# FFN input projection rebuilt as a seven-product block scheme, with SBUF rings merged and the second gate modulation moved to the tensor engine

A Trainium2 kernel in Tile, reviewed for correctness before it was run.

## The reference

~~~python
import math
import jax, jax.numpy as jnp
from jax import lax
import numpy as np
D_MODEL = 1024
BATCH = 1
SEQ = 512
DEPTH = 1
CHUNK = 64
Q_BLOCK = 128
SB_HEADS = 8
SB_HEAD_DIM = 64
SB_WIDTH = SB_HEADS * SB_HEAD_DIM
SSM_WIDTH = D_MODEL // 2
SSM_GROUP = 16
SSM_GROUPS = SSM_WIDTH // SSM_GROUP
SSM_STATE = 64
DT_MIN = 1e-3
DT_MAX = 1e-1
FFN_HIDDEN = ((8 * D_MODEL // 3 + 255) // 256) * 256
IN_SPLITS = (SB_WIDTH, 2 * SB_WIDTH, 3 * SB_WIDTH, 3 * SB_WIDTH + SSM_WIDTH,
             3 * SB_WIDTH + SSM_WIDTH + D_MODEL)
IN_COLS = 3 * SB_WIDTH + SSM_WIDTH + 2 * D_MODEL
N_MOD = 6
DEEPNORM_ALPHA = (2 * DEPTH) ** 0.25
DEEPNORM_BETA = (8 * DEPTH) ** -0.25
LN_EPS = 1e-5
kernel_name = "hybrid_sb_s5_deepnorm_adaln"
def _normalize(x):
    xf = x.astype(jnp.float32)
    mu = jnp.mean(xf, axis=-1, keepdims=True)
    var = jnp.mean(jnp.square(xf - mu), axis=-1, keepdims=True)
    return ((xf - mu) * lax.rsqrt(var + LN_EPS)).astype(x.dtype)
def _layer_norm(x, g, b):
    return _normalize(x) * g + b
def stick_breaking_attention(q, k, v):
    b, s, h, dh = q.shape
    nb = s // Q_BLOCK
    f32 = jnp.float32
    qb = q.astype(f32).reshape(b, nb, Q_BLOCK, h, dh).transpose(1, 0, 3, 2, 4)
    kt = k.astype(f32).transpose(0, 2, 1, 3)
    vt = v.astype(f32).transpose(0, 2, 1, 3)
    key_pos = jnp.arange(s, dtype=jnp.int32)
    scale = 1.0 / math.sqrt(dh)
    def one_block(args):
        q_blk, blk = args
        q_pos = blk * Q_BLOCK + jnp.arange(Q_BLOCK, dtype=jnp.int32)
        z = jnp.einsum('bhqd,bhkd->bhqk', q_blk, kt) * scale
        causal = key_pos[None, :] < q_pos[:, None]
        log_beta = jax.nn.log_sigmoid(z)
        log_one_minus = jnp.where(causal, log_beta - z, 0.0)
        after = lax.cumsum(log_one_minus, axis=3, reverse=True) - log_one_minus
        w = jnp.where(causal, jnp.exp(log_beta + after), 0.0)
        return jnp.einsum('bhqk,bhkd->bhqd', w, vt)
    out = lax.map(one_block, (qb, jnp.arange(nb, dtype=jnp.int32)))
    return out.transpose(1, 0, 3, 2, 4).reshape(b, s, h * dh).astype(v.dtype)
def s5_branch(u, a_re, a_im, log_dt, b_re, b_im, c_re, c_im, d_skip, w_glu, b_glu):
    f32 = jnp.float32
    c64 = jnp.complex64
    bsz, s, _ = u.shape
    n_chunks = s // CHUNK
    uf = u.astype(f32)
    lam = lax.complex(a_re.astype(f32), a_im.astype(f32))
    dt = jnp.exp(log_dt.astype(f32))[:, None]
    lam_dt = lam * dt
    lam_bar = jnp.exp(lam_dt)
    b_mat = lax.complex(b_re.astype(f32), b_im.astype(f32))
    b_bar = ((lam_bar - 1.0) / lam)[..., None] * b_mat
    c_mat = lax.complex(c_re.astype(f32), c_im.astype(f32))
    steps = jnp.arange(1, CHUNK + 1, dtype=f32)
    powers = jnp.exp(lam_dt[None] * steps[:, None, None].astype(c64))
    a_seq = jnp.broadcast_to(lam_bar[None, None], (CHUNK, bsz, SSM_GROUPS, SSM_STATE))
    u_chunks = uf.reshape(bsz, n_chunks, CHUNK, SSM_GROUPS, SSM_GROUP).transpose(1, 2, 0, 3, 4)
    def combine(left, right):
        a_l, b_l = left
        a_r, b_r = right
        return a_r * a_l, a_r * b_l + b_r
    def step(state, u_c):
        bu = jnp.einsum('gpc,lbgc->lbgp', b_bar, u_c.astype(c64))
        _, h_loc = lax.associative_scan(combine, (a_seq, bu), axis=0)
        h = h_loc + powers[:, None] * state[None]
        y = jnp.einsum('gcp,lbgp->lbgc', c_mat, h).real
        return h[-1], y
    state0 = jnp.zeros((bsz, SSM_GROUPS, SSM_STATE), c64)
    _, ys = lax.scan(step, state0, u_chunks)
    y = ys.transpose(2, 0, 1, 3, 4).reshape(bsz, s, SSM_WIDTH)
    y = y + d_skip.astype(f32) * uf
    y = jax.nn.gelu(y)
    y = y * jax.nn.sigmoid(y @ w_glu.astype(f32) + b_glu.astype(f32))
    return y.astype(u.dtype)
def token_mixer(h, w_in, w_sb_up, a_re, a_im, log_dt, b_re, b_im, c_re, c_im,
                d_skip, w_glu, b_glu, w_ssm_up, w_out):
    bsz, s, _ = h.shape
    proj = h @ w_in
    q, k, v, u, g_sb, g_ssm = jnp.split(proj, IN_SPLITS, axis=-1)
    shp = (bsz, s, SB_HEADS, SB_HEAD_DIM)
    y_sb = stick_breaking_attention(q.reshape(shp), k.reshape(shp), v.reshape(shp)) @ w_sb_up
    y_ssm = s5_branch(u, a_re, a_im, log_dt, b_re, b_im, c_re, c_im,
                      d_skip, w_glu, b_glu) @ w_ssm_up
    merged = jax.nn.sigmoid(g_sb) * y_sb + jax.nn.sigmoid(g_ssm) * y_ssm
    return merged @ w_out
def swiglu_ffn(h, w_ffn_in, w_ffn_out):
    gate, up = jnp.split(h @ w_ffn_in, 2, axis=-1)
    return (jax.nn.silu(gate) * up) @ w_ffn_out
def setup_inputs(seed: int = 0) -> dict:
    key = jax.random.key(seed)
    ks = jax.random.split(key, 32)
    f32 = jnp.float32
    def nrm(k, shape, scale):
        return jax.random.normal(k, shape, f32) * scale
    G, P, Cg = SSM_GROUPS, SSM_STATE, SSM_GROUP
    n = jnp.arange(P, dtype=f32)
    return {
        "x": nrm(ks[0], (BATCH, SEQ, D_MODEL), 1.0),
        "c": nrm(ks[1], (BATCH, D_MODEL), 1.0),
        "w_ada": nrm(ks[2], (DEPTH, D_MODEL, N_MOD * D_MODEL), 0.5 * D_MODEL ** -0.5),
        "b_ada": nrm(ks[3], (DEPTH, N_MOD * D_MODEL), 0.02),
        "w_in": nrm(ks[4], (DEPTH, D_MODEL, IN_COLS), D_MODEL ** -0.5),
        "w_sb_up": nrm(ks[5], (DEPTH, SB_WIDTH, D_MODEL), SB_WIDTH ** -0.5),
        "ssm_a_re": -0.5 + nrm(ks[6], (DEPTH, G, P), 0.01),
        "ssm_a_im": math.pi * n + nrm(ks[7], (DEPTH, G, P), 0.01),
        "ssm_log_dt": jax.random.uniform(ks[8], (DEPTH, G), f32,
                                         math.log(DT_MIN), math.log(DT_MAX)),
        "ssm_b_re": nrm(ks[9], (DEPTH, G, P, Cg), (2 * Cg) ** -0.5),
        "ssm_b_im": nrm(ks[10], (DEPTH, G, P, Cg), (2 * Cg) ** -0.5),
        "ssm_c_re": nrm(ks[11], (DEPTH, G, Cg, P), P ** -0.5),
        "ssm_c_im": nrm(ks[12], (DEPTH, G, Cg, P), P ** -0.5),
        "ssm_d": 1.0 + nrm(ks[13], (DEPTH, SSM_WIDTH), 0.1),
        "w_glu": nrm(ks[14], (DEPTH, SSM_WIDTH, SSM_WIDTH), SSM_WIDTH ** -0.5),
        "b_glu": nrm(ks[15], (DEPTH, SSM_WIDTH), 0.02),
        "w_ssm_up": nrm(ks[16], (DEPTH, SSM_WIDTH, D_MODEL), SSM_WIDTH ** -0.5),
        "w_out": nrm(ks[17], (DEPTH, D_MODEL, D_MODEL), D_MODEL ** -0.5 * DEEPNORM_BETA),
        "ln1_g": 1.0 + nrm(ks[18], (DEPTH, D_MODEL), 0.02),
        "ln1_b": nrm(ks[19], (DEPTH, D_MODEL), 0.02),
        "w_ffn_in": nrm(ks[20], (DEPTH, D_MODEL, 2 * FFN_HIDDEN), D_MODEL ** -0.5),
        "w_ffn_out": nrm(ks[21], (DEPTH, FFN_HIDDEN, D_MODEL), FFN_HIDDEN ** -0.5 * DEEPNORM_BETA),
        "ln2_g": 1.0 + nrm(ks[22], (DEPTH, D_MODEL), 0.02),
        "ln2_b": nrm(ks[23], (DEPTH, D_MODEL), 0.02),
    }
def reference(x, c, w_ada, b_ada, w_in, w_sb_up, ssm_a_re, ssm_a_im, ssm_log_dt,
              ssm_b_re, ssm_b_im, ssm_c_re, ssm_c_im, ssm_d, w_glu, b_glu,
              w_ssm_up, w_out, ln1_g, ln1_b, w_ffn_in, w_ffn_out, ln2_g, ln2_b):
    c_act = jax.nn.silu(c)
    for l in range(DEPTH):
        mod = c_act @ w_ada[l] + b_ada[l]
        sh_m, sc_m, g_m, sh_f, sc_f, g_f = [m[:, None, :] for m in jnp.split(mod, N_MOD, axis=-1)]
        h = _normalize(x) * (1.0 + sc_m) + sh_m
        y = token_mixer(h, w_in[l], w_sb_up[l], ssm_a_re[l], ssm_a_im[l], ssm_log_dt[l],
                        ssm_b_re[l], ssm_b_im[l], ssm_c_re[l], ssm_c_im[l], ssm_d[l],
                        w_glu[l], b_glu[l], w_ssm_up[l], w_out[l])
        x = _layer_norm(DEEPNORM_ALPHA * x + (1.0 + g_m) * y, ln1_g[l], ln1_b[l])
        h = _normalize(x) * (1.0 + sc_f) + sh_f
        y = swiglu_ffn(h, w_ffn_in[l], w_ffn_out[l])
        x = _layer_norm(DEEPNORM_ALPHA * x + (1.0 + g_f) * y, ln2_g[l], ln2_b[l])
    return x
_first_inputs = setup_inputs
def setup_inputs(seed=0):
    import zlib
    import numpy as np
    out = dict(_first_inputs(seed))
    spreads = {}
    factors = {'b_ada': 3.236,
     'ssm_a_re': 64.0,
     'ssm_a_im': 43.608,
     'ssm_log_dt': 47.528,
     'ssm_b_re': 61.256,
     'ssm_b_im': 61.48,
     'ssm_c_re': 58.856,
     'ssm_c_im': 58.608,
     'ssm_d': 4.351,
     'b_glu': 24.702,
     'ln1_g': 8.007,
     'ln1_b': 7.846,
     'ln2_g': 7.895,
     'ln2_b': 8.189}
    for name, (base, spread) in spreads.items():
        noise = np.random.default_rng([zlib.crc32(name.encode()), seed]).standard_normal(out[name].shape)
        drawn = base * np.exp(spread * noise) if base else spread * noise
        out[name] = __import__('jax').numpy.asarray(drawn.astype(out[name].dtype))
    for name, factor in factors.items():
        out[name] = (out[name] * factor).astype(out[name].dtype)
    return out
_narrow_inputs = setup_inputs
def setup_inputs(seed=0):
    out = dict(_narrow_inputs(seed))
    wider = {'ln1_g': 3.26, 'ln1_b': 3.26, 'ln2_g': 3.16, 'ln2_b': 3.16}
    for name, times in wider.items():
        mean = out[name].mean()
        out[name] = (mean + times * (out[name] - mean)).astype(out[name].dtype)
    return out
_drawn_inputs = setup_inputs
def setup_inputs(seed=0):
    import zlib
    import numpy as np
    out = dict(_drawn_inputs(seed))
    spreads = {}
    factors = {}
    for name, (base, spread) in spreads.items():
        noise = np.random.default_rng([zlib.crc32(name.encode()), seed]).standard_normal(out[name].shape)
        drawn = base * np.exp(spread * noise) if base else spread * noise
        out[name] = __import__('jax').numpy.asarray(drawn.astype(out[name].dtype))
    for name, factor in factors.items():
        out[name] = (out[name] * factor).astype(out[name].dtype)
    return out
~~~

## The kernel before

This version passed the check below.

Parts that the change does not touch are left out, as marked.

~~~python
import math
from collections import deque
from contextlib import ExitStack, contextmanager
import numpy as np
import concourse.bacc as bacc
import concourse.bass as bass
import concourse.tile as tile
from concourse import mybir
from concourse.bass_utils import run_bass_kernel_spmd
from concourse.masks import make_identity
F32 = mybir.dt.float32
F32R = mybir.dt.float32r
I32 = mybir.dt.int32
AF = mybir.ActivationFunctionType
ALU = mybir.AluOpType
P = 128
S = 512
D = 1024
KC = D // P
NT = S // P
T = 4
NQ = 16
FH = 2816
NF = FH // P
ALPHA = 2.0 ** 0.25
EPS = 1e-5
BIG = 1e30
MAGIC = 1.5 * 2.0 ** 23
def _parts(x, bits):
    out = []
    for b in bits:
        m = 2.0 ** (b - 1 - math.floor(math.log2(abs(x))))
        out.append(math.floor(x * m) / m)
        x -= out[-1]
    return out + [float(np.float32(x))]
C1, C2, C3 = _parts(2 * math.pi, (8, 10))
C23 = float(np.float32(2 * math.pi - C1))
LN2A, LN2B = _parts(math.log(2.0), (14,))
NS = 56
NRAW = 3
NHI = 4
LATER = {**{("gate", i): 1 for i in range(9, 16)}, **{("up", i): 1 for i in range(4)}, ("out", 0): 1}
GPRE = 8
KEEP = 4
CUT = 3
PL = 5
TAIL = 256
ENG, FENG = "VGVVVGVGGGGVVGGG", "GGGVGGGG"
XE, BE, ME, HE = "GVGG", "VVVV", "VVAVAAAV", "GGVGGGVV"
LAST = 6
FIRST = 4
class Slots:
    def __init__(self, things):
        self.free = deque(things)
    def get(self):
        return self.free.popleft()
    def put(self, *things):
        self.free.extend(things)
def _build(tc, I, out):
    nc = tc.nc
    V, G = nc.vector, nc.gpsimd
    tt, ts, stt = V.tensor_tensor, V.tensor_scalar, V.scalar_tensor_tensor
    act, acopy = nc.scalar.activation, nc.scalar.copy
    cnt = [0]
    def nm(s):
        cnt[0] += 1
        return f"{s}_{cnt[0]}"
    names = ["first", "feed", "ssm", "qkv", "later", "attn", "gates", "mix", "ffn"]
    streams = {n: 100000 * (i + 1) for i, n in enumerate(names)}
    @contextmanager
    def prio(name):
        old = tc.cur_priority
        tc.cur_priority = streams[name]
        yield
        streams[name] = tc.cur_priority
        tc.cur_priority = old
    sig, lns = [], []
    @contextmanager
    def after(instrs):
        with ExitStack() as st:
            for i in instrs:
                st.enter_context(tc.issue_after(i.ins))
            yield
    def exp_table(instrs):
        with after(instrs):
            return nc.scalar.preload_act_table_set("natural_log_exp_and_others")
    const = tc.alloc_tile_pool(name="const", bufs=1)
    wp = tc.alloc_tile_pool(name="wp", bufs=2)
    psp = tc.alloc_tile_pool(name="psp", bufs=1, space=bass.MemoryType.PSUM)
    def ct(shape, s, dt=F32):
        return const.tile(shape, dt, tag=s, name=s)
    hbuf = [ct([P, KC, S], f"h{i}", F32R) for i in range(2)]
    hpairs = [[h[:, k, :] for h in hbuf] for k in range(KC)]
    places = deque(range(NS))
    tiles = {}
    def get(dt=F32):
        i = places.popleft()
        ap = const.tile([P, 512], dt, tag=f"s{i}", name=nm(f"s{i}"))
        tiles[id(ap)] = (i, ap)
        return ap
    def put(*aps):
        for ap in aps:
            places.append(tiles.pop(id(ap))[0])
    banks = [psp.tile([P, 512], F32, tag=f"b{i}", name=f"b{i}") for i in range(8)]
    def load(o, i):
        return tc.keep_in_program_order(nc.sync.dma_start(out=o, in_=i))
    def mm(o, lhsT, rhs, start, stop, **kw):
        return nc.tensor.matmul(o, lhsT, rhs, start=start, stop=stop, skip_group_check=True, **kw)
    def mm3(o, a, b, start, stop):
        r = mm(o, a[0], b[0], start, False)
        mm(o, a[0], b[1], False, False)
        mm(o, a[1], b[0], False, stop)
        return r
    def sub(dst, a, b, eng=V):
        return eng.tensor_tensor(dst, a, b, ALU.subtract)
    def split(x, n=512, eng=V, keep=False):
        h, l = get(F32R), get(F32R)
        acopy(h[:, :n], x[:, :n])
        sub(l[:, :n], x[:, :n], h[:, :n], eng)
        if not keep:
            put(x)
        return h, l
    def unit(view, a, b, eng=V):
        with prio("feed"):
            raw = wp.tile([P, D], F32, tag="raw", name=nm("raw"), bufs=NRAW)
            load(raw.rearrange("p (a b) -> p a b", a=a), view)
            hi = wp.tile([P, D], F32R, tag="whi", name=nm("whi"), bufs=NHI)
            lo = wp.tile([P, D], F32R, tag="wlo", name=nm("wlo"), bufs=NHI)
            acopy(hi, raw)
            sub(lo, raw, hi, eng)
        return hi.rearrange("p (a b) -> p a b", a=a), lo.rearrange("p (a b) -> p a b", a=a)
    def slot_unit(view, a, b, eng=V):
        raw = wp.tile([P, D], F32, tag="raw", name=nm("raw"), bufs=NRAW)
        load(raw.rearrange("p (a b) -> p a b", a=a), view)
        return [split(raw[:, h * 512:(h + 1) * 512], 512, eng, keep=True) for h in range(2)]
    def bc(ap, shape, axes):
        for a in axes:
            ap = ap.unsqueeze(a)
        return ap.to_broadcast(shape)
    rows128 = lambda ap: ap.rearrange("(k p) n -> p k n", p=P)
    w_in, w_glu, w_up, w_sb = rows128(I["w_in"]), rows128(I["w_glu"]), rows128(I["w_ssm_up"]), rows128(I["w_sb_up"])
    w_o, w_f, w_d, w_ada = rows128(I["w_out"]), rows128(I["w_ffn_in"]), rows128(I["w_ffn_out"]), rows128(I["w_ada"])
    cv = ct([P, KC], "cv")
    bfm = ct([P, 48], "bfm")
    xs = [[get(), get()] for _ in range(NT)]
    with prio("first"):
        for i in range(NT):
            for j in range(2):
                load(xs[i][j], I["x"][i * P:(i + 1) * P, j * 512:(j + 1) * 512])
            if i == 1:
                load(cv, I["c_t"])
                load(bfm, I["b_ada_t"])
    nc.scalar.preload_act_table_set("natural_log_exp_and_others")
    ident = ct([P, P], "ident")
# ... lines 155 to 158 left out
    V.memset(cst[:, 0:1], 1.0)
    V.memset(cst[:, 1:2], EPS)
    V.memset(cst[:, 2:3], math.pi / 2)
    V.memset(cst[:, 3:4], -math.pi / 2)
    V.memset(cst[:, 4:5], 0.0)
    one_c, eps_c, hpi_c, nhpi_c, zero_c = (cst[:, i:i + 1] for i in range(5))
    ca = ct([P, KC], "ca")
    caz = ct([P, KC, 32], "caz")
    V.memset(caz, 0.0)
    act(ca, cv, AF.Exp, scale=-1.0)
    V.tensor_scalar_add(ca, ca, 1.0)
    V.reciprocal(ca, ca)
    V.tensor_mul(ca, ca, cv)
    V.tensor_copy(caz[:, :, 0:1], ca.unsqueeze(2))
    for j in (1, 4):
        V.tensor_scalar_add(bfm[:, j * 8:j * 8 + 8], bfm[:, j * 8:j * 8 + 8], 1.0)
    bview = bfm.rearrange("p (j k) -> p j k", j=6)
    def ada_acc(dst, src, n, init=None):
        m = D // n
        for k in range(KC):
            if k % m == 0:
                raw = wp.tile([P, D], F32, tag="ra", name=nm("ra"), bufs=2).rearrange("p (k n) -> p k n", k=m)
                load(raw, src[:, k:k + m, :])
            r_ = raw[:, k % m, :]
            if k == 0 and init is None:
                ts(dst, r_, ca[:, 0:1], None, ALU.mult)
            else:
                stt(dst, r_, ca[:, k:k + 1], init if k == 0 else dst, ALU.mult, ALU.add)
    def ada_gate(j, i, dst):
        col = j * D + i * 256
        G.memset(dst, 0.0)
        load(dst[0:1, :], I["b_ada"][0:1, col:col + 256])
        ada_acc(dst, w_ada[:, :, col:col + 256], 256, dst)
    def bcast(name):
        g = []
        for i in range(2):
            x_ = get()
            load(x_, I[name][0:1, i * 512:(i + 1) * 512].partition_broadcast(P))
            g.append(x_)
        return g
    def norm_stats(halves, pre=()):
        st = wp.tile([P, 4, 6], F32, tag="st", name=nm("st"), bufs=4)
        mv = wp.tile([P, 4], F32, tag="mv", name=nm("mv"), bufs=8)
        for i, x in enumerate(halves):
            V.bn_stats(st[:, i, :], x)
        V.bn_aggr(mv[:, 0:2], st[:, 0:len(halves)].rearrange("p a b -> p (a b)"))
        with after(pre):
            act(mv[:, 2:3], mv[:, 1:2], AF.Ln, bias=eps_c)
            lns.append(act(mv[:, 2:3], mv[:, 2:3], AF.Exp, scale=-0.5))
        stt(mv[:, 3:4], mv[:, 0:1], -1.0, mv[:, 2:3], ALU.mult, ALU.mult)
        return mv[:, 0:1], mv[:, 2:3], mv[:, 3:4]
    def cols(slot, widths):
        o, r = 0, []
        for w in widths:
            r.append(slot[:, o:o + w])
            o += w
        assert o <= 512
        return r
    with prio("first"):
        spar_, sbc_ = get(), [get(), get()]
        spar = spar_[:, 0:64]
        stats = [norm_stats(x) for x in xs]
        for j in range(2):
            for i in range(NT):
                mu, rstd, nmr = stats[i]
                if j:
                    act(xs[i][j], xs[i][j], AF.Identity, bias=nmr, scale=rstd)
                else:
                    ts(xs[i][j], xs[i][j], mu, rstd, ALU.subtract, ALU.mult)
        pu, pq = banks[0:4], banks[4:6]
        hT = hpairs
    mods = {}
    ws_ = {}
    def prep(kc):
        with prio("first"):
            if kc < 2 or kc % 2 == 0:
# ... lines 235 to 237 left out
                for m in range(2):
                    for k in range(0, KC, kk):
                        raw = wp.tile([P, D], F32, tag=("whi", "wlo")[m], name=nm("wa"), bufs=NHI)
                        raws[k, m] = raw.rearrange("p (k n) -> p k n", n=n * P)
                for k in range(0, KC, step := kk // 2 if n == 1 else kk):
                    for m in range(2):
                        k1 = k - k % kk
                        load(raws[k1, m][:, k - k1:k - k1 + step], w_ada[:, k:k + step, m * D + kc * P:m * D + (kc + n) * P])
                pa = banks[6]
                nk = KC * n // 2
                for k in range(nk):
                    for g in range(4):
                        k_ = k if n == 2 else (g % 2) * nk + k
                        r = k_ % kk
                        mm(pa[32 * g:32 * g + 32, 0:P], caz[:, k_, :], raws[k_ - r, g // 2][:, r, g % n * P:g % n * P + P],
                           k == 0, k == nk - 1, tile_position=(0, 32 * g))
                ac = get()
                acopy(ac[:, 0:P], pa[:, 0:P])
                pt = banks[6][:, 256:256 + P]
                nc.tensor.transpose(pt[:, 0:P], ac[:, 0:P], ident)
# ... lines 258 to 303 left out
    def rounded(e, n, x, by, less=0.0):
        e.tensor_scalar(n, x, by, less, ALU.mult, ALU.subtract)
        e.tensor_scalar(n, n, MAGIC, MAGIC, ALU.add, ALU.subtract)
    def reduce_angle(e, p_, n, parts, less=0.125):
        rounded(e, n, p_, 1.0 / (2 * math.pi), less)
        for c in parts:
            e.scalar_tensor_tensor(p_, n, -c, p_, ALU.mult, ALU.add)
    def exp_f32(e, dst, x, n, ni):
        e.tensor_scalar(x, x, 200.0, -200.0, ALU.min, ALU.max)
        rounded(e, n, x, 1.0 / math.log(2.0))
# ... lines 314 to 323 left out
    sins = []
    def sincos(sn, cs, a):
        for o, b in ((sn, nhpi_c), (cs, zero_c)):
            act(o, a, AF.Abs, bias=b)
# ... lines 328 to 333 left out
    with prio("ssm"):
# ... lines 335 to 403 left out
        tt(t4, lim[:, :, 5:9], cib, ALU.mult)
        tt(wbr, wbr, t4, ALU.subtract)
        tt(wbi, lre[:, :, 5:9], cib, ALU.mult)
        tt(t4, lim[:, :, 5:9], crb, ALU.mult)
        tt(wbi, wbi, t4, ALU.add)
    fcnt = [0]
    def fbank():
        fcnt[0] += 1
        return banks[6 + fcnt[0] % 2]
    def fm_one(view, h, K=KC, o=None, eng=V):
        w = unit(view, K, P, eng) if K == KC else view
        o = fbank() if o is None else o
        for kc in range(K):
            mm3(o, [x[:, kc, :] for x in w], h[kc], kc == 0, kc == K - 1)
        return o
    qT, kT, vT = ([get() for _ in range(4)] for _ in range(3))
    gm_acc, sf_acc = [], []
    gpre = [get() for _ in range(GPRE)]
    gs, gb = [], []
    def evac_q(p_, i, dst, scale):
        with prio("feed"):
            act(dst[i], p_, AF.Copy, scale=scale)
    U = [get() for _ in range(4)]
    with prio("first"):
        for l in range(T):
            for s in range(4):
                src = pu[l][:, s * P:(s + 1) * P].rearrange("p (q c) -> p q c", q=4)
                dst = U[s].rearrange("p (q l c) -> p q l c", q=4, l=T)[:, :, l, :]
                acopy(dst, src) if s % 2 else V.tensor_copy(dst, src)
    for m in range(2):
        evac_q(pq[m], m, qT, 0.125)
    bk = Slots(banks[0:6])
    sA, sB = slice(0, 64), slice(64, 128)
    def cmul_part(dst, x, y, z, w, op, nl, eng=V):
        a_, b_ = get(), get()
        a, b = (x_[:, :64 * nl].rearrange("p (q l c) -> p q l c", q=4, l=nl) for x_ in (a_, b_))
        eng.tensor_tensor(a, x, y, ALU.mult)
        eng.tensor_tensor(b, z, w, ALU.mult)
        eng.tensor_tensor(dst[sA][..., 0, :], a[sA], b[sA], op)
        eng.tensor_tensor(dst[sB][..., 1, :], a[sB], b[sB], op)
        put(a_, b_)
    def ssm_slice(s):
        q4 = slice(4 * s, 4 * s + 4)
        sn, cs = tabs[s]
        shb = [P, 4, T, 16]
        bl_ = [get(), get()]
# ... lines 450 to 453 left out
        br_, bi_ = bc(b_re[:, q4], shb, [2]), bc(b_im[:, q4], shb, [2])
        cmul_part(bl[0], wr_, br_, wi_, bi_, ALU.subtract, T)
        cmul_part(bl[1], wr_, bi_, wi_, br_, ALU.add, T)
        LT = []
        for i in range(2):
            pt = bk.get()
            for q in range(4):
                nc.tensor.transpose(pt[:, q * P:(q + 1) * P], bl[i][:, q].rearrange("p l g c -> p (l g c)"), ident)
            LT.append(get())
            acopy(LT[i], pt)
            bk.put(pt)
        pt = bk.get()
        for q in range(4):
            nc.tensor.transpose(pt[:, q * P:(q + 1) * P], U[s][:, q * P:(q + 1) * P], ident)
        UT = get()
        acopy(UT, pt)
        bk.put(pt)
        put(U[s])
        shc = [P, 4, 5, 16]
        ce = []
        for i in range(2):
            x_ = wp.tile([P, 640], F32, tag="ce", name=nm("ce"), bufs=2)
            G.memset(x_, 0.0)
            ce.append(x_.rearrange("p (q l g c) -> p q l g c", q=4, l=5, g=2))
        l5 = [bc(x[:, q4, 0:5], shc, [3]) for x in (lre, lim, nre, nim)]
        cr_, ci_ = bc(c_re[:, q4], shc, [2]), bc(c_im[:, q4], shc, [2])
        cmul_part(ce[0], l5[0], cr_, l5[1], ci_, ALU.subtract, 5, G)
        cmul_part(ce[1], l5[3], cr_, l5[2], ci_, ALU.add, 5, G)
        pd = bk.get()
        bb = [get(), get()]
        for i in range(2):
            acopy(bb[i].rearrange("p (q l c) -> p q l c", q=4, l=T),
                  bc(bl[i][:, :, T - 1].rearrange("p q g c -> p q (g c)"), [P, 4, T, 32], [2]))
        put(*bl_)
        for q in range(4):
            for i in range(2):
                mm(pd[:, q * P:(q + 1) * P], bb[i][:, q * P:(q + 1) * P],
                   ce[i][:, q, 0:T].rearrange("p l g c -> p (l g c)"), i == 0 and q == 0, i == 1)
        put(*bb)
        Dm = get()
        G.memset(Dm, 0.0)
        D3 = as4(Dm)
        for l in range(T):
            rows = slice(32 * l, 32 * l + 32)
            acopy(D3[rows, :, 32 * l:P], as4(pd)[rows, :, 0:P - 32 * l])
        bk.put(pd)
        for q in range(4):
            stt(D3[:, q, :], ident, dsk[:, 4 * s + q:4 * s + q + 1], D3[:, q, :], ALU.mult, ALU.add)
        Sre, Sim = bk.get(), bk.get()
        for q in range(4):
            qs = slice(q * P, (q + 1) * P)
            mm(Sre[:, qs], LT[0][:, qs], UT[:, qs], q == 0, True)
            mm(Sim[:, qs], LT[1][:, qs], UT[:, qs], q == 0, True)
        put(*LT)
        rt = get()
        acopy(as4(rt), bc(mg[:, q4, 4], [P, 4, P], [2]))
        V.memset(as4(rt)[:, :, 0:1], 0.0)
        b1, b2, b3, b4 = (get() for _ in range(4))
        g1, g2, g3, g4 = b1, b2, b3, b4
        tt(g1, Sre, cs, ALU.mult)
        tt(g2, Sim, sn, ALU.mult)
        tt(g1, g1, g2, ALU.add)
        tt(g3, Sim, cs, ALU.mult)
        tt(g4, Sre, sn, ALU.mult)
        tt(g3, g3, g4, ALU.subtract)
        bk.put(Sre, Sim)
        V.tensor_tensor_scan(g2, rt, g1, 0.0, ALU.mult, ALU.add)
# ... lines 521 to 523 left out
        V.memset(as4(xi)[:, :, 0:1], 0.0)
        tt(g1, g2, cs, ALU.mult)
        tt(g3, g4, sn, ALU.mult)
        tt(as4(xr)[:, :, 1:P], as4(g1)[:, :, 0:P - 1], as4(g3)[:, :, 0:P - 1], ALU.subtract)
        tt(g1, g2, sn, ALU.mult)
        tt(g3, g4, cs, ALU.mult)
        tt(as4(xi)[:, :, 1:P], as4(g1)[:, :, 0:P - 1], as4(g3)[:, :, 0:P - 1], ALU.add)
        put(rt, b1, b2, b3, b4, sn, cs)
        py = bk.get()
        for q in range(4):
            qs = slice(q * P, (q + 1) * P)
            mm(py[:, qs], xr[:, qs], ce[0][:, q, 1:5].rearrange("p l g c -> p (l g c)"), q == 0, False)
            mm(py[:, qs], xi[:, qs], ce[1][:, q, 1:5].rearrange("p l g c -> p (l g c)"), False, False)
            mm(py[:, qs], UT[:, qs], Dm[:, qs], False, True)
        put(xr, xi, UT, Dm)
        y_ = get()
        acopy(y_.rearrange("p (l q c) -> p l q c", l=T, q=4), py.rearrange("p (q l c) -> p l q c", q=4, l=T))
        bk.put(py)
        return y_
    def qk_tile(i):
        o = fm_one(w_in[:, :, 256 + P * i:256 + P + P * i], hT, eng=G)
        if i < 2:
            evac_q(o, 2 + i, qT, 0.125)
# ... lines 547 to 583 left out
    HALVES = [(0, [(384, [(0, 0, 256), (1, 256, 128)])]),
              (256, [(512, [(0, 0, 256), (1, 256, 256)]), (384, [(2, 0, 256), (3, 256, 128)])])]
    HEAD = slice(0, 64), slice(64, 128)
    attnT = []
    last_exp = []
    def half_head(a, q_, k_, kl, vs, at, q0, layout, Z):
# ... lines 590 to 603 left out
        L = []
# ... lines 605 to 624 left out
        W = []
# ... lines 626 to 655 left out
    for hp in range(4):
# ... lines 657 to 674 left out
        for a in range(2):
            with prio("attn"):
                for i, (q0, layout) in enumerate(HALVES):
                    half_head(a, q_, k_, kl, vs, at, q0, layout, banks[3 * a + i:3 * a + 1 + 2 * i])
            for g in range(2):
                i = 4 * hp + 2 * a + g
                with prio("gates"):
                    gate_tile(i, G)
                later(("gate", i))
        put(*q_, *k_, kl, *vs)
        with prio("attn"):
            attnT.append(split(at))
    bk = Slots(banks)
    yT, gelus = [], []
    with prio("mix"):
        for y_ in ys:
            with after(last_exp[-6:]):
                gelus.append(act(y_, y_, AF.Gelu_apprx_tanh))
            pt = bk.get()
            for l in range(T):
                nc.tensor.transpose(pt[:, l * P:(l + 1) * P], y_[:, l * P:(l + 1) * P], ident)
            x_ = get()
            acopy(x_.rearrange("p (j l) -> p l j", l=T), pt.rearrange("p (l j) -> p l j", l=T))
            bk.put(pt)
            put(y_)
            yT.append(x_)
    def sigmoid(o, i, **kw):
        with after(gelus + crit):
            sig.append(act(o, i, AF.Sigmoid, **kw))
    bglu = ct([P, 4], "bglu")
    crit = []
    with prio("mix"):
        l1g, l1b = bcast("ln1_g"), bcast("ln1_b")
        load(bglu, I["b_glu_t"])
        yS = [split(y, keep=True) for y in yT]
        yG = []
        for m in range(4):
            if m % 2 == 0:
                w = unit(glu_w[m // 2], 4, 256)
            o = bk.get()
            fm_one([x[:, :, m % 2 * P:(m % 2 + 1) * P] for x in w], yS, 4, o)
            g = get()
            sigmoid(g, o, bias=bglu[:, m:m + 1])
            bk.put(o)
            tt(g, g, yT[m], ALU.mult)
            yG.append(split(g))
            later(("glu", m))
        crit = sig[-1:]
# ... lines 723 to 725 left out
        for i in range(4):
            w = unit(up_w[i][0], 4, 256)
            for m in range(2):
                g = gs[2 * i + m]
                sigmoid(g, g)
                o = bk.get()
                fm_one([x[:, :, m * P:(m + 1) * P] for x in w], yG, 4, o)
                tt(g, o, g, ALU.mult)
                bk.put(o)
            w = unit(up_w[i][1], 4, 256)
            for m in range(2):
                g, g2 = gb[2 * i + m], gs[2 * i + m]
                sigmoid(g, g)
                o = bk.get()
                fm_one([x[:, :, m * P:(m + 1) * P] for x in w], attnT, 4, o)
                tt(g, o, g, ALU.mult)
                bk.put(o)
                tt(g, g, g2, ALU.add)
                put(g2)
                mg2.append(split(g))
            later(("up", i))
        for x in yG + attnT:
            put(*x)
    h2 = hpairs
    x1 = []
    with prio("mix"):
        sf = []
        gmx = [get(), get()]
        pg = [bk.get(), bk.get()]
        for i in range(2):
            mm(pg[i], ones, gm_acc[i], True, True)
            act(gmx[i], pg[i], AF.Identity, bias=one_c)
        bk.put(*pg)
        put(*gm_acc)
        pre = exp_table(sig)
        def proj(blocks):
            for i in blocks:
                po[i] = [bk.get(), bk.get()]
                xr[i] = [get(), get()]
                for h in range(2):
                    load(xr[i][h], I["x"][i * P:(i + 1) * P, h * 512:(h + 1) * 512])
                G.tensor_scalar(xr[i][1], xr[i][1], ALPHA, None, ALU.mult)
            for k in range(KC):
                view, eng = w_o[:, k:k + 1, :], (V, G)[ENG[k + 8 * (blocks[0] // 2)] == "G"]
                if k >= KEEP:
                    wo[k] = [[x[:, 0, h * 512:(h + 1) * 512] for x in w] for w in [unit(view, 1, D, eng)] for h in range(2)]
# ... lines 772 to 775 left out
            for ks, bs in [([k], blocks) for k in range(cut)] + [(range(cut, KC), [i]) for i in blocks]:
                for i in bs:
                    for k in ks:
                        for h in range(2):
                            mm3(po[i][h], [a[:, i * P:(i + 1) * P] for a in mg2[k]], wo[k][h], k == 0, k == KC - 1)
        po, xr, wo = {}, {}, {}
        def ln1_block(i):
            tk = slice(i * P, (i + 1) * P)
            z = []
            for h in range(2):
                p_ = po[i][h]
                z_ = get()
                tt(z_, p_, gmx[h], ALU.mult)
                bk.put(p_)
                if h:
                    (V, G)[XE[i] == "G"].tensor_tensor(z_, xr[i][h], z_, ALU.add)
                else:
                    stt(z_, xr[i][h], ALPHA, z_, ALU.mult, ALU.add)
                put(xr[i][h])
                z.append(z_)
            mu, rstd, nmr = norm_stats(z, [pre])
            act(z[1], z[1], AF.Identity, bias=nmr, scale=rstd)
            tt(z[1], z[1], l1g[1], ALU.mult)
            (V, G)[BE[i] == "G"].tensor_tensor(z[1], z[1], l1b[1], ALU.add)
            stt(z[0], z[0], mu, l1g[0], ALU.subtract, ALU.mult)
            stt(z[0], z[0], rstd, l1b[0], ALU.mult, ALU.add)
            x1.append(z)
            mu, rstd, nmr = norm_stats(z, [pre])
            for h in range(2):
                n1 = get()
                if h:
                    act(n1, z[h], AF.Identity, bias=nmr, scale=rstd)
                else:
                    ts(n1, z[h], rstd, nmr, ALU.mult, ALU.add)
                tp = bk.get()
                for k in range(4):
                    nc.tensor.transpose(tp[:, k * P:(k + 1) * P], n1[:, k * P:(k + 1) * P], ident)
                for k in range(4):
                    kc = 4 * h + k
                    ks = slice(k * P, (k + 1) * P)
                    if ME[2 * i + h] == "V":
                        ts(n1[:, ks], tp[:, ks], sfx[:, 1, kc:kc + 1], sfx[:, 0, kc:kc + 1], ALU.mult, ALU.add)
                    else:
                        act(n1[:, ks], tp[:, ks], AF.Identity, bias=sfx[:, 0, kc:kc + 1], scale=sfx[:, 1, kc:kc + 1])
                bk.put(tp)
                src = n1.rearrange("p (k n) -> p k n", k=4)
                hi, lo = (x[:, 4 * h:4 * h + 4, tk] for x in hbuf)
                acopy(hi, src)
                sub(lo, src, hi, (V, G)[HE[2 * i + h] == "G"])
                put(n1)
        proj([0, 1])
        ps = bk.get()
        for j in range(16):
            mm(ps[:, j:j + 1], sf_acc[j // 4][:, j % 4 * P:j % 4 * P + P], ones[:, 0:1], j == 0, True)
        sfx = ct([P, 2, KC], "sfx")
        tt(sfx, ps[:, 0:16].rearrange("p (j k) -> p j k", j=2), bview[:, 3:5, :], ALU.add)
        bk.put(ps)
        put(*sf_acc)
        proj([2, 3])
        for x in mg2:
            put(*x)
        for k in range(KEEP):
            for x in wo[k]:
                put(*x)
        for i in range(NT):
            with prio(("first", "feed")[i // 2]):
                ln1_block(i)
        put(*l1g, *l1b)
    with prio("ffn"):
        first, wx = [], []
        for i in range(FIRST):
            for c in (0, FH):
                view = w_f[:, :, c + P * i:c + P * i + P]
                if len(first) < NHI:
                    w = unit(view, KC, P, (V, G)[FENG[len(first)] == "G"])
                    w = [[x[:, k, :] for x in w] for k in range(KC)]
                else:
                    pair = slot_unit(view, KC, P, (V, G)[FENG[len(first)] == "G"])
                    wx += pair
                    w = [[x[:, k % 4 * P:k % 4 * P + P] for x in pair[k // 4]] for k in range(KC)]
                first.append(w)
        part = [get() for _ in range(FIRST)]
        for n0 in (0, 256):
            ts_ = slice(n0, n0 + 256)
            for i in range(FIRST):
                o = bk.get()
                for c in range(2):
                    for kc in range(KC):
                        mm3(o[:, 256 * c:256 * c + 256], first[2 * i + c][kc], [x[:, ts_] for x in h2[kc]],
                            kc == 0 and c == 0, kc == KC - 1)
                g = part[i][:, ts_]
                with after(lns[-1:]):
                    last_silu = act(g, o[:, 0:256], AF.Silu)
                tt(g, o[:, 256:512], g, ALU.mult)
                bk.put(o)
        acts = [split(g) for g in part]
        for x in wx:
            put(*x)
        for i in range(FIRST, NF):
            if i == 6:
                gfx = gmx
                for j in range(4):
                    ada_gate(5, j, gfx[j // 2][:, j % 2 * 256:j % 2 * 256 + 256])
            if i == 12:
                for j in range(2):
                    p_ = bk.get()
                    mm(p_, ones, gfx[j], True, True)
                    act(gfx[j], p_, AF.Identity, bias=one_c)
                    bk.put(p_)
            og, ou = bk.get(), bk.get()
            fm_one(w_f[:, :, P * i:P * i + P], h2, o=og)
            fm_one(w_f[:, :, FH + P * i:FH + P * i + P], h2, o=ou)
            g = get()
            last_silu = act(g, og, AF.Silu)
            tt(g, ou, g, ALU.mult)
            bk.put(og, ou)
            acts.append(split(g))
        with after([last_silu]):
            for m in range(NT):
                for h in range(2):
                    act(x1[m][h], x1[m][h], AF.Copy, scale=ALPHA)
        pf = [[bk.get(), bk.get()] for i in range(NT)]
        for kc in range(NF - LAST):
            w = unit(w_d[:, kc:kc + 1, :], 1, D)
            for m in range(NT):
                for h in range(2):
                    mm3(pf[m][h], [a[:, m * P:(m + 1) * P] for a in acts[kc]],
                        [x[:, 0, h * 512:(h + 1) * 512] for x in w], kc == 0, False)
            put(*acts[kc])
        l2g, l2b = bcast("ln2_g"), bcast("ln2_b")
        order, ws = [], {}
        for kc in range(NF - LAST, NF):
            view = w_d[:, kc:kc + 1, :]
            if kc < NF - NHI:
                ws[kc] = slot_unit(view, 1, D)
                order.append(kc)
            else:
                w = unit(view, 1, D)
                ws[kc] = [[x[:, 0, h * 512:(h + 1) * 512] for x in w] for h in range(2)]
                order.insert(kc - NF + NHI if kc < NF - 1 else LAST, kc)
        pre = exp_table([last_silu])
        zl, tail = get(), slice(512 - TAIL, 512)
        tt(zl[:, tail], pf[NT - 1][1][:, tail], gfx[1][:, tail], ALU.mult)
        tt(zl[:, tail], zl[:, tail], x1[NT - 1][1][:, tail], ALU.add)
        for m in range(NT):
            end = m == NT - 1
            z = [get(), zl if end else get()]
            pieces = [(0, 0, 512)] + ([(1, 0, 512 - TAIL), (1, 512 - TAIL, TAIL)] if end else [(1, 0, 512)])
            for h, c0, n in pieces:
                p_ = (pf[0][0] if c0 else pf[m][h])[:, c0:c0 + n]
                for kc in order:
                    mm3(p_, [a[:, m * P:(m + 1) * P] for a in acts[kc]],
                        [x[:, c0:c0 + n] for x in ws[kc][h]], c0 > 0 and kc == order[0], kc == order[-1])
            for h, c0, n in pieces:
                z_, p_ = z[h][:, c0:c0 + n], (pf[0][0] if c0 else pf[m][h])[:, c0:c0 + n]
                if c0:
                    tt(p_, p_, gfx[h][:, c0:c0 + n], ALU.mult)
                    tt(z_, p_, z_, ALU.add)
                else:
                    tt(z_, p_, gfx[h][:, c0:c0 + n], ALU.mult)
                    tt(z_, z_, x1[m][h][:, c0:c0 + n], ALU.add)
            mu, rstd, nmr = norm_stats([z[h][:, c0:c0 + n] for h, c0, n in pieces], [pre])
            if not end:
                for h in range(2):
                    act(z[h], z[h], AF.Identity, bias=nmr, scale=rstd)
                    tt(z[h], z[h], l2g[h], ALU.mult)
                    G.tensor_tensor(z[h], z[h], l2b[h], ALU.add)
                    load(out[m * P:(m + 1) * P, h * 512:(h + 1) * 512], z[h])
            else:
                for h, c0, c1 in ((0, 0, 128), (1, 0, 512), (0, 128, 512)):
                    z_, g_, b_ = (x[h][:, c0:c1] for x in (z, l2g, l2b))
                    if c0 == 0 and h == 0:
                        act(z_, z_, AF.Identity, bias=nmr, scale=rstd)
                        G.tensor_tensor(z_, z_, g_, ALU.mult)
                        G.tensor_tensor(z_, z_, b_, ALU.add)
                    else:
                        stt(z_, z_, mu, g_, ALU.subtract, ALU.mult)
                        stt(z_, z_, rstd, b_, ALU.mult, ALU.add)
                        (load if h else nc.scalar.dma_start)(out[m * P:(m + 1) * P, h * 512:(h + 1) * 512], z[h])
    psp.release()
    wp.release()
    const.release()
def _arrays(inputs):
    g = {k: np.asarray(v) for k, v in inputs.items()}
    c = np.ascontiguousarray
    pairs = lambda a: a.reshape(NQ, 2, 64, *a.shape[2:]).transpose(1, 2, 0, *range(3, a.ndim + 1)).reshape(P, NQ, *a.shape[2:])
    a_re, a_im = pairs(g["ssm_a_re"][0]), pairs(g["ssm_a_im"][0])
    ldt = pairs(np.broadcast_to(g["ssm_log_dt"][0][:, None], (32, 64)))
    dsk = np.tile(g["ssm_d"][0].reshape(NQ, 32).T, (T, 1))
    bc = [pairs(g["ssm_b_re"][0]), pairs(g["ssm_b_im"][0]),
          pairs(g["ssm_c_re"][0].transpose(0, 2, 1)), pairs(g["ssm_c_im"][0].transpose(0, 2, 1))]
    return {
        "x": c(g["x"][0]),
        "c_t": c(g["c"][0].reshape(KC, P).T),
        "w_ada": c(g["w_ada"][0]),
        "b_ada": c(g["b_ada"]),
        "b_ada_t": c(g["b_ada"][0].reshape(48, P).T),
        "w_in": c(g["w_in"][0]),
        "w_sb_up": c(g["w_sb_up"][0]),
# ... lines 975 to 987 left out
def kernel(**inputs):
    arrays = _arrays(inputs)
    nc = bacc.Bacc("TRN2", target_bir_lowering=False, num_devices=1)
    I = {n: nc.dram_tensor(n, a.shape, mybir.dt.from_np(a.dtype), kind="ExternalInput").ap() for n, a in arrays.items()}
    out = nc.dram_tensor("out", (S, D), F32, kind="ExternalOutput").ap()
    with tile.TileContext(nc, schedule_with_timeline_sim=True) as tc:
        _build(tc, I, out)
    r = run_bass_kernel_spmd(nc, [arrays], core_ids=[0])
    return r.results[0]["out"].reshape(1, S, D)
~~~

## The change

The change cuts tensor-engine work in the FFN input projection. Each group of two gate tiles and two up tiles is treated as a 2x2 block product over halves of K and halves of the tokens, and is computed with seven block products in Winograd's form instead of eight. The combined activations are built once from the fp32 transposed tiles that `ln1_block` now keeps in `hf`, and the combined weights are built per group with `plus`. To make room, the `ra` and `ce` buffers join an eight-deep `raw` ring and the slot pool shrinks to 53. The last gate modulation uses zero-padded `caz` columns on the tensor engine instead of vector accumulation.

~~~diff
--- before.py
+++ after.py
@@ -35,21 +35,22 @@
     return out + [float(np.float32(x))]
 C1, C2, C3 = _parts(2 * math.pi, (8, 10))
 C23 = float(np.float32(2 * math.pi - C1))
 LN2A, LN2B = _parts(math.log(2.0), (14,))
-NS = 56
-NRAW = 3
+NS = 53
+NRAW = 8
 NHI = 4
 LATER = {**{("gate", i): 1 for i in range(9, 16)}, **{("up", i): 1 for i in range(4)}, ("out", 0): 1}
 GPRE = 8
 KEEP = 4
 CUT = 3
 PL = 5
 TAIL = 256
-ENG, FENG = "VGVVVGVGGGGVVGGG", "GGGVGGGG"
+ENG, FENG = "VGVVVGVGGGGVVGGG", "GGGV"
 XE, BE, ME, HE = "GVGG", "VVVV", "VVAVAAAV", "GGVGGGVV"
 LAST = 6
-FIRST = 4
+FIRST = 2
+ND = (NF - FIRST) // 2
 class Slots:
     def __init__(self, things):
         self.free = deque(things)
     def get(self):
@@ -176,9 +177,9 @@
     def ada_acc(dst, src, n, init=None):
         m = D // n
         for k in range(KC):
             if k % m == 0:
-                raw = wp.tile([P, D], F32, tag="ra", name=nm("ra"), bufs=2).rearrange("p (k n) -> p k n", k=m)
+                raw = wp.tile([P, D], F32, tag="raw", name=nm("ra"), bufs=NRAW).rearrange("p (k n) -> p k n", k=m)
                 load(raw, src[:, k:k + m, :])
             r_ = raw[:, k % m, :]
             if k == 0 and init is None:
                 ts(dst, r_, ca[:, 0:1], None, ALU.mult)
@@ -188,8 +189,20 @@
         col = j * D + i * 256
         G.memset(dst, 0.0)
         load(dst[0:1, :], I["b_ada"][0:1, col:col + 256])
         ada_acc(dst, w_ada[:, :, col:col + 256], 256, dst)
+    def ada_gate_pe(j, i, dst):
+        col = j * D + i * 256
+        G.memset(dst, 0.0)
+        load(dst[0:1, :], I["b_ada"][0:1, col:col + 256])
+        o = bk.get()
+        for k0 in (0, 4):
+            raw = wp.tile([P, D], F32, tag="raw", name=nm("ra"), bufs=NRAW).rearrange("p (k n) -> p k n", k=4)
+            load(raw, w_ada[:, k0:k0 + 4, col:col + 256])
+            for g in range(4):
+                mm(o[32 * g:32 * g + 32, 0:256], caz[:, k0 + g, :], raw[:, g, :], k0 == 0, k0 == 4, tile_position=(0, 32 * g))
+        tt(dst, o[:, 0:256], dst, ALU.add)
+        bk.put(o)
     def bcast(name):
         g = []
         for i in range(2):
             x_ = get()
@@ -471,9 +484,9 @@
         put(U[s])
         shc = [P, 4, 5, 16]
         ce = []
         for i in range(2):
-            x_ = wp.tile([P, 640], F32, tag="ce", name=nm("ce"), bufs=2)
+            x_ = wp.tile([P, D], F32, tag="raw", name=nm("ce"), bufs=NRAW)[:, 0:640]
             G.memset(x_, 0.0)
             ce.append(x_.rearrange("p (q l g c) -> p q l g c", q=4, l=5, g=2))
         l5 = [bc(x[:, q4, 0:5], shc, [3]) for x in (lre, lim, nre, nim)]
         cr_, ci_ = bc(c_re[:, q4], shc, [2]), bc(c_im[:, q4], shc, [2])
@@ -746,9 +759,9 @@
             later(("up", i))
         for x in yG + attnT:
             put(*x)
     h2 = hpairs
-    x1 = []
+    x1, hf = [], {}
     with prio("mix"):
         sf = []
         gmx = [get(), get()]
         pg = [bk.get(), bk.get()]
@@ -821,9 +834,9 @@
                 src = n1.rearrange("p (k n) -> p k n", k=4)
                 hi, lo = (x[:, 4 * h:4 * h + 4, tk] for x in hbuf)
                 acopy(hi, src)
                 sub(lo, src, hi, (V, G)[HE[2 * i + h] == "G"])
-                put(n1)
+                hf[h, i] = n1
         proj([0, 1])
         ps = bk.get()
         for j in range(16):
             mm(ps[:, j:j + 1], sf_acc[j // 4][:, j % 4 * P:j % 4 * P + P], ones[:, 0:1], j == 0, True)
@@ -845,18 +858,18 @@
         first, wx = [], []
         for i in range(FIRST):
             for c in (0, FH):
                 view = w_f[:, :, c + P * i:c + P * i + P]
-                if len(first) < NHI:
+                if len(first) < 2:
                     w = unit(view, KC, P, (V, G)[FENG[len(first)] == "G"])
                     w = [[x[:, k, :] for x in w] for k in range(KC)]
                 else:
                     pair = slot_unit(view, KC, P, (V, G)[FENG[len(first)] == "G"])
                     wx += pair
                     w = [[x[:, k % 4 * P:k % 4 * P + P] for x in pair[k // 4]] for k in range(KC)]
                 first.append(w)
         part = [get() for _ in range(FIRST)]
-        for n0 in (0, 256):
+        def first_half(n0):
             ts_ = slice(n0, n0 + 256)
             for i in range(FIRST):
                 o = bk.get()
                 for c in range(2):
@@ -864,57 +877,169 @@
                         mm3(o[:, 256 * c:256 * c + 256], first[2 * i + c][kc], [x[:, ts_] for x in h2[kc]],
                             kc == 0 and c == 0, kc == KC - 1)
                 g = part[i][:, ts_]
                 with after(lns[-1:]):
-                    last_silu = act(g, o[:, 0:256], AF.Silu)
+                    act(g, o[:, 0:256], AF.Silu)
                 tt(g, o[:, 256:512], g, ALU.mult)
                 bk.put(o)
-        acts = [split(g) for g in part]
+        half = lambda k0, n0: [[x[:, n0:n0 + 256] for x in h2[k]] for k in range(k0, k0 + 4)]
+        def piece(dp, c, k0):
+            with prio("feed"):
+                raw = wp.tile([P, D], F32, tag="raw", name=nm("raw"), bufs=NRAW)
+                col = c + P * (FIRST + 2 * dp)
+                load(raw.rearrange("p (a b) -> p a b", a=4), w_f[:, k0:k0 + 4, col:col + 256])
+            return raw
+        def plus(x, y):
+            with prio("feed"):
+                r = wp.tile([P, D], F32, tag="raw", name=nm("raw"), bufs=NRAW)
+                tt(r, x, y, ALU.add)
+            return r
+        def operand(x):
+            with prio("feed"):
+                hi = wp.tile([P, D], F32R, tag="whi", name=nm("whi"), bufs=NHI)
+                lo = wp.tile([P, D], F32R, tag="wlo", name=nm("wlo"), bufs=NHI)
+                acopy(hi, x)
+                sub(lo, x, hi)
+            return hi, lo
+        def product(o, x, h, first):
+            w = operand(x)
+            for q in range(2):
+                for k in range(4):
+                    cs = slice(k * 256 + q * P, k * 256 + q * P + P)
+                    mm3(o[:, q * 256:q * 256 + 256], [x_[:, cs] for x_ in w], h[k], first and q == 0 and k == 0, k == 3)
+        def split_h(fs, scale=1.0):
+            r = []
+            for kp in range(2):
+                h, l = get(F32R), get(F32R)
+                held.extend((h, l))
+                for j, f in enumerate(fs):
+                    src = f.rearrange("p (k n) -> p k n", k=4)[:, 2 * kp:2 * kp + 2]
+                    h_, l_ = (x.rearrange("p (k n) -> p k n", k=2)[:, :, j * P:(j + 1) * P] for x in (h, l))
+                    act(h_, src, AF.Copy, scale=scale)
+                    stt(l_, src, scale, h_, ALU.mult, ALU.subtract)
+                r += [[x[:, k * 256:k * 256 + 256] for x in (h, l)] for k in range(2)]
+            return r
+        held = []
+        def combine():
+            hN, hM, hB, hD = [], [], [], []
+            with prio("feed"):
+                for j in range(2):
+                    n, m, t, u = (get() for _ in range(4))
+                    sub(n, hf[0, j], hf[0, j + 2])
+                    tt(m, hf[1, j + 2], n, ALU.add)
+                    sub(t, hf[1, j + 2], hf[0, j + 2])
+                    sub(u, m, hf[1, j])
+                    put(*(hf[h, i] for h in range(2) for i in (j, j + 2)))
+                    for l, x_ in zip((hN, hM, hB, hD), (n, m, t, u)):
+                        l.append(x_)
+                r = split_h(hN), split_h(hM, -1.0), split_h(hB), split_h(hD)
+                put(*hN, *hM, *hB, *hD)
+            return r
+        dps = [{} for _ in range(ND)]
+        silus = []
+        def silu(x):
+            with after(lns[-1:]):
+                silus.append(act(x, x, AF.Silu))
+        def p_x1(dp):
+            d = dps[dp]
+            d["a"], d["c"] = piece(dp, 0, 0), None
+            d["X"], d["c1"] = bk.get(), get()
+            product(d["X"], d["a"], half(0, 0), True)
+            acopy(d["c1"], d["X"])
+        def p_b(dp):
+            d = dps[dp]
+            d["b"] = piece(dp, 0, 4)
+            o = bk.get()
+            product(o, d["b"], half(4, 0), True)
+            tt(d["c1"], o, d["c1"], ALU.add)
+            bk.put(o)
+            silu(d["c1"])
+        first_half(0)
+        for dp in range(2):
+            p_x1(dp)
+        for dp in range(2):
+            p_b(dp)
+        first_half(256)
+        hN, hM, hB, hD = combine()
         for x in wx:
             put(*x)
-        for i in range(FIRST, NF):
-            if i == 6:
-                gfx = gmx
-                for j in range(4):
-                    ada_gate(5, j, gfx[j // 2][:, j % 2 * 256:j % 2 * 256 + 256])
-            if i == 12:
+        acts, spent = [], []
+        gfx = gmx
+        for g in part:
+            h_ = split(g)
+            acts.append(lambda m, h_=h_: [x[:, m * P:(m + 1) * P] for x in h_])
+            spent.append(list(h_))
+        for dp in range(ND):
+            d, nxt = dps[dp], 2 <= dp + 1 < ND
+            c_, d_ = piece(dp, FH, 0), piece(dp, FH, 4)
+            s1 = plus(c_, d_)
+            s2 = plus(s1, d["a"])
+            product(d["X"], s2, hM, False)
+            v = get()
+            acopy(v, d["X"])
+            y = bk.get()
+            product(y, s1, hN, True)
+            product(d["X"], plus(d["a"], c_), hB, False)
+            w = get()
+            acopy(w, d["X"])
+            tt(w, y, w, ALU.add)
+            if nxt:
+                p_x1(dp + 1)
+            product(d["X"], d_, hD, False)
+            stt(d["c1"], d["X"], -1.0, d["c1"], ALU.mult, ALU.mult)
+            bk.put(d["X"])
+            if nxt:
+                p_b(dp + 1)
+            product(y, plus(s2, d["b"]), half(4, 256), False)
+            tt(v, y, v, ALU.add)
+            bk.put(y)
+            silu(v)
+            stt(v, w, -1.0, v, ALU.mult, ALU.mult)
+            put(w)
+            d["f"] = d["c1"], v
+            if 2 <= dp < 6:
+                j = dp - 2
+                ada_gate_pe(5, j, gfx[j // 2][:, j % 2 * 256:j % 2 * 256 + 256])
+            if dp == 6:
                 for j in range(2):
                     p_ = bk.get()
                     mm(p_, ones, gfx[j], True, True)
                     act(gfx[j], p_, AF.Identity, bias=one_c)
                     bk.put(p_)
-            og, ou = bk.get(), bk.get()
-            fm_one(w_f[:, :, P * i:P * i + P], h2, o=og)
-            fm_one(w_f[:, :, FH + P * i:FH + P * i + P], h2, o=ou)
-            g = get()
-            last_silu = act(g, og, AF.Silu)
-            tt(g, ou, g, ALU.mult)
-            bk.put(og, ou)
-            acts.append(split(g))
-        with after([last_silu]):
+        put(*held)
+        def parts(dp):
+            h_ = [split(f) for f in dps[dp]["f"]]
+            for q in range(2):
+                acts.append(lambda m, q=q: [x[:, q * 256 + m % 2 * P:q * 256 + m % 2 * P + P] for x in h_[m // 2]])
+            spent.extend([[], [x for y in h_ for x in y]])
+        with after(silus[-1:]):
             for m in range(NT):
                 for h in range(2):
                     act(x1[m][h], x1[m][h], AF.Copy, scale=ALPHA)
         pf = [[bk.get(), bk.get()] for i in range(NT)]
         for kc in range(NF - LAST):
+            if kc == len(acts):
+                parts((kc - FIRST) // 2)
             w = unit(w_d[:, kc:kc + 1, :], 1, D)
             for m in range(NT):
                 for h in range(2):
-                    mm3(pf[m][h], [a[:, m * P:(m + 1) * P] for a in acts[kc]],
+                    mm3(pf[m][h], acts[kc](m),
                         [x[:, 0, h * 512:(h + 1) * 512] for x in w], kc == 0, False)
-            put(*acts[kc])
+            put(*spent[kc])
         l2g, l2b = bcast("ln2_g"), bcast("ln2_b")
         order, ws = [], {}
         for kc in range(NF - LAST, NF):
+            if kc == len(acts):
+                parts((kc - FIRST) // 2)
             view = w_d[:, kc:kc + 1, :]
             if kc < NF - NHI:
                 ws[kc] = slot_unit(view, 1, D)
                 order.append(kc)
             else:
                 w = unit(view, 1, D)
                 ws[kc] = [[x[:, 0, h * 512:(h + 1) * 512] for x in w] for h in range(2)]
                 order.insert(kc - NF + NHI if kc < NF - 1 else LAST, kc)
-        pre = exp_table([last_silu])
+        pre = exp_table(silus[-1:])
         zl, tail = get(), slice(512 - TAIL, 512)
         tt(zl[:, tail], pf[NT - 1][1][:, tail], gfx[1][:, tail], ALU.mult)
         tt(zl[:, tail], zl[:, tail], x1[NT - 1][1][:, tail], ALU.add)
         for m in range(NT):
@@ -923,9 +1048,9 @@
             pieces = [(0, 0, 512)] + ([(1, 0, 512 - TAIL), (1, 512 - TAIL, TAIL)] if end else [(1, 0, 512)])
             for h, c0, n in pieces:
                 p_ = (pf[0][0] if c0 else pf[m][h])[:, c0:c0 + n]
                 for kc in order:
-                    mm3(p_, [a[:, m * P:(m + 1) * P] for a in acts[kc]],
+                    mm3(p_, acts[kc](m),
                         [x[:, c0:c0 + n] for x in ws[kc][h]], c0 > 0 and kc == order[0], kc == order[-1])
             for h, c0, n in pieces:
                 z_, p_ = z[h][:, c0:c0 + n], (pf[0][0] if c0 else pf[m][h])[:, c0:c0 + n]
                 if c0:
~~~

## The check

The check is the build for the chip, then a run in the instruction-level simulator with its race detector on. The run must end, and the outputs must be finite and agree with the reference within bounds. The ways it can end:

A. it passes
B. a data race: two accesses to the same memory (SBUF, PSUM or DRAM) that nothing orders, a PSUM bank conflict among them
C. a semaphore race: a wait that different increments can meet, or an increment or clear that is not ordered with a wait and can change what the wait sees
D. deadlock or hang: instructions wait on each other for ever, whether the build finds the cycle, the simulator stops, or the run times out
E. NaN or inf turns up in an output or on the way
F. wrong values: finite, but they differ from the reference by more than the check allows
G. a read of memory that was never written or still holds another tile's data, or an access out of bounds
H. the build refuses the kernel: no space, an operand or instruction that the hardware rules do not allow, or a check of the builder such as low-precision accumulation
I. the chip stops the program with an error

## The review, before the run

**Algebra.** Write the weights as a, b (gate, K halves) and c, d (up), and the activations as B11..B22 (K half, token half).
- `combine` gives hN = B11−B12, hM = −(B22+B11−B12), hB = B22−B12 and hD = B22+B11−B12−B21.
- After the `s2` product, X = aB11 + (a+c+d)hM. Adding (a+c)hB and then d·hD gives X = −(cB11+dB21), which is the negated up tile for the first token half. `stt(d["c1"], d["X"], -1.0, d["c1"], ...)` restores the sign.
- `v` holds X after the `s2` product. Adding y = (c+d)hN + (s2+b)B22 gives aB12+bB22.
- `w` is X after hB plus y before its last product, which equals −(cB12+dB22). Its sign is also restored. All four outputs are right.

**Layouts.** `hf[h, i]` is [feature, 4 chunks, 128 tokens]. `split_h` packs j=0,1 into 256-token runs, which matches `half`. `product` writes `o` as [feature, q, 256], and `parts` reads `q * 256 + m % 2 * P` from `h_[m // 2]`. With ND=10, `parts` runs at kc=2,4,…,20 for dp=0..9. The last column is 22·128 = FH. All safe.

**PSUM bits.** Only `first and q == 0 and k == 0` clears the bank. The q=1 columns then overwrite, because their bits are clear. Later products on X and y use start=False on set bits, so they add. As the Trainium skill's page on PSUM states, the last-matmul flag changes nothing on the chip, so adding after stop is sound there; in this kernel `mm` also passes `skip_group_check=True`. Mid-sum reads (`acopy(v, d["X"])`, `tt(w, y, w, ALU.add)`) are ordered by Tile against the next product on that bank.

**Banks.** Two X banks, one y and one temporary are held at most. All eight are free again before `pf`.

**`raw` ring, 8 deep.** The peak is at dp=0: A0, A1, B0, B1, C0, D0, s1 and s2 make exactly 8. The next tile, `plus(d["a"], c_)`, comes after `operand(s1)` has released s1. From dp=1 on, two fewer tiles carry over. `ce` holds two tiles per slice, and nothing later in the slice takes another. First writes per tag follow code order, so code order is itself a feasible schedule. The `issue_after` edges and ordered loads also point backwards.

**`whi`/`wlo`, 4 deep.** `first` now keeps two pairs through `first_half(256)`. Each product before that point needs one more, which fits.

**Slots.** At `combine`: x1 8, hf 8, gmx 2, wx 8, part 2, c1 2, plus temporaries. This peaks at 46. At dp=9: x1 8, gmx 2, held 16, part splits 4, earlier results 18, and c1, v, w, for 51 of 53. The GLU stage appears to reach about 53, but `later` is not shown, so that count is an inference. Every `put` in the shown new code follows the last use.

**`ada_gate_pe`.** Each `g` writes its own quadrant, with start at k0=0 and accumulation at k0=4. The other rows are sums of zeros. `ones` adds the four partial rows and the bias. The rewrite of `gmx` follows its last read in `ln1_block`.

**Table order.** `silus[-1]` is the last `silu(v)`. The preload and the x1 scaling wait on it.

**SBUF.** The slots lose 6 KiB, `ra` 8 KiB and `ce` 5 KiB, while `raw` gains 20 KiB, a net +1 KiB. The large buffers come to 106+32+32+32 = 202 KiB of about 208. The small constants must fit in the rest, and some are hidden.

**Numerics.** Combined operands have about twice the standard deviation, so rounding error grows by a few times. Every product still uses the three-term hi/lo split, and the sums are fp32.

**Least trust:** capacity, meaning the 1 KiB growth and the 53 slots in phases that are not shown. The exact fit of the `raw` ring comes next, and then the extra rounding.

Chances: A 0.73, B 0.02, C 0.01, D 0.06, E 0.01, F 0.07, G 0.02, H 0.07, I 0.01.

Forecast: A.

## The result

The version passed the check. It also gave the right result on a Trainium2 chip.

## Why

No earlier try and no run with a part left out is shown. The passing run and the chip result show that the whole holds. The reasons below come from the code.

**Partial sums captured at the right moments.** X is copied three times, each time between two products.
- `acopy(d["c1"], d["X"])` takes a·B11.
- `acopy(v, d["X"])` follows the `s2` product.
- `acopy(w, d["X"])` follows the `hB` product and precedes `product(d["X"], d_, hD, False)`.

Tile orders each copy against the next write to that bank. Each copy must see exactly that prefix of the sum: with `acopy(w, ...)` one product later, d·hD would enter the second up tile. That slip was not run.

**Written bits.** In `product` only `first and q == 0 and k == 0` sets the start flag. It clears the bank once, the q=1 columns then overwrite, and every later `product` into the same X or y passes `False` and adds. The Trainium skill's page on PSUM says that a start flag clears the bits of the whole bank in the quadrants written. A `True` on the `s2` product would therefore have thrown a·B11 away without an error (not run).

**Signs.** X ends as −(cB11 + dB21), and `w` as −(cB12 + dB22). The −1.0 in the two `stt` calls turns both back. `split_h(hM, -1.0)` supplies the minus sign that the scheme needs, and its low part uses the same scale: `stt(l_, src, scale, h_, ...)`.

**The `raw` ring.** Before dp=0 the code holds a and b of groups 0 and 1. Adding `c_`, `d_`, `s1` and `s2` makes eight, which is `NRAW = 8`.

With seven, `s2` would be the waiter, and in code order it stands before the remaining reads of all seven holders.
- `s1` is read by the instruction that writes `s2`.
- `b` of group 0 is next read by `plus(s2, d["b"])`.
- `a` and `c_` of group 0 wait for `plus(d["a"], c_)`, a later `raw` tile.
- `d_` is next read by its `operand`, whose `whi` tile comes after those of `s2` and of that tile.
- The two tiles of group 1 wait for `raw` tiles of dp=1.

No slot could come free, so the build would find a deadlock (not run). With eight, the ninth tile, `plus(d["a"], c_)`, comes after `operand(s1)` has finished with `s1`. From dp=1 on only two tiles carry over, so six are held at the same point.

**The `whi`/`wlo` rings.** `if len(first) < 2` keeps two pairs through `first_half(256)` and leaves two for the four products in between. The old bound `< NHI` would have left none for them until the scheduler had run the later `first_half(256)`. What that gives was not run.

**Slots.** `combine` peaks at 46. The group loop peaks at dp=9 with 8 + 2 + 16 + 4 + 18 + 3 = 51 of 53. An overrun would have raised an error from `places.popleft()` at build time, so the pass also settles the phases whose lines are left out.

**SBUF.** The change adds about 1 KiB per partition. The build accepted it. The remaining margin is not shown.

**Gate modulation.** In `ada_gate_pe` each `g` has its own 32-partition quadrant, so the four starts at `k0 == 0` do not clear each other. Rows without a value are sums of zeros, and the product with `ones` adds the four partial rows and the bias.

**Numerics.** The standard deviation of the combined operands grows by at most about a factor of two if their terms are independent, for example in the four-term `hD` and `plus(s2, d["b"])`. Each product still uses three hi/lo terms. The run shows that the error stays within the bounds, but not by how much.

## On a chip

The simulator models written bits and flags races, but it does not by itself settle the chip's timing or its exact rounding; here the chip also gave the right result. That the chip raises no error for a misplaced start flag rests on the skill's PSUM page; how much numerical margin the chip run had is not shown.

## The review in hindsight

The forecast of A was right. The deciding steps were the algebra worked through to "All four outputs are right", and the ring count that "make exactly 8" and then showed why the ninth tile finds `s1` released.

One count is loose: "Two X banks, one y and one temporary are held at most". Reading the loop gives three at once. In `p_x1(dp + 1)` the held banks are two X and y; `p_b(dp + 1)` comes after `bk.put(d["X"])`, so its temporary sits beside one X and y. The bound was on the safe side and changed nothing.

The review also showed that eight `raw` tiles suffice but did not ask what seven would do, which would have shown how exact the fit is. Its doubt about the slot count in lines that are left out was fairly marked as an inference, and the build settled it.

## What to carry to other kernels

When a block product is rebuilt with fewer multiplications, expand every output by hand, including the partial sums copied out between products and the signs restored at the end. Then check that, once a bank's first matmul has carried the start flag, no later one into the same 32-partition quadrants carries it while a sum there is still being added to, since on the chip it drops the sum without an error. When buffers are merged into one ring, count the tiles live at the worst trip, and for the next tile find a holder whose remaining reads all stand earlier in the code.
